# A change to a kernel

A Trainium2 kernel in raw Bass. Each change is traced through the code before it is run; then its result is given, and at the end why.

## The inputs

From the reference program:

~~~python
D_MODEL = 1024
BATCH = 1
SEQ = 512
DEPTH = 1
MEM_LEN = 256
HEAD_DIM = 64
A_HEADS = 8
A_KV_HEADS = 2
A_HALF_WIN = 128
B_HEADS = 8
B_BRANCHES = ((128, 1), (512, 4), (2048, 16))
MIX_WIDTH = (A_HEADS + B_HEADS) * HEAD_DIM
IN_SIZES = (A_HEADS * HEAD_DIM, A_KV_HEADS * HEAD_DIM, A_KV_HEADS * HEAD_DIM,
            B_HEADS * HEAD_DIM, B_HEADS * HEAD_DIM, B_HEADS * HEAD_DIM)
N_BUCKETS = 32
MAX_DISTANCE = 1024
X_HEADS = 4
X_HEAD_DIM = D_MODEL // X_HEADS
N_GROUPS = 4
EXPERTS_PER_GROUP = 8
TOP_K = 2
D_EXPERT = 512
ALPHA = (2.0 * DEPTH) ** 0.25
BETA = (8.0 * DEPTH) ** -0.25
LN_EPS = 1e-5
NEG = -1e30
kernel_name = "hybrid_dilated_window_moe_encoder"
~~~

The reference program's inputs, by name, type and shape:

~~~text
x: float32 [1, 512, 1024]
mem: float32 [1, 256, 1024]
ln_in_g: float32 [1024]
ln_in_b: float32 [1024]
w_in: float32 [1, 1024, 2304]
rel_bias: float32 [32, 16]
sink_a: float32 [1, 8]
norm_a_g: float32 [1, 512]
norm_b_g: float32 [1, 512]
w_out: float32 [1, 1024, 1024]
ln1_g: float32 [1, 1024]
ln1_b: float32 [1, 1024]
xq: float32 [1, 1024, 1024]
xkv: float32 [1, 1024, 2048]
xo: float32 [1, 1024, 1024]
ln2_g: float32 [1, 1024]
ln2_b: float32 [1, 1024]
w_group: float32 [1, 1024, 4]
b_group: float32 [1, 4]
w_router: float32 [1, 1024, 32]
b_router: float32 [1, 32]
w_gate: float32 [1, 4, 8, 1024, 512]
w_up: float32 [1, 4, 8, 1024, 512]
w_down: float32 [1, 4, 8, 512, 1024]
ln3_g: float32 [1, 1024]
ln3_b: float32 [1, 1024]
~~~

## The kernel

This version passes the check below. Parts that the changes do not touch are left out, as marked.

~~~python
from contextlib import ExitStack
import concourse.bass as bass
from concourse import mybir
F32 = mybir.dt.float32
F32R = mybir.dt.float32r
BF16 = mybir.dt.bfloat16
I32 = mybir.dt.int32
U32 = mybir.dt.uint32
ALU = mybir.AluOpType
ACT = mybir.ActivationFunctionType
AX = mybir.AxisListType.X
P = 128
D = 1024
KC = D // P
SEQ = 512
NT = SEQ // P
MEM = 256
MT = MEM // P
HD = 64
XH, XD = 4, 256
NG, EG = 4, 8
# ... lines 22 to 28 left out
HALF = 64
# ... lines 30 to 48 left out
def job_of(name, i):
    return JOBS[name][i]
def evacs(engine, job):
    return sum(letter in (engine, "B") for letter in EVAC[:job + 1])
# ... lines 53 to 57 left out
PIECES = 4
POOL_SLABS = ["xv1", "xq0", "xo1"]
PAIRS = [("A", j) for j in range(4)] + [("B", j) for j in range(4)]
def head_of(pair, hb):
    group, j = PAIRS[pair]
# ... lines 63 to 67 left out
def build(nc, x, mem, ln_in_g, ln_in_b, w_in, rel_bias, sink_a, norm_a_g, norm_b_g, w_out, ln1_g, ln1_b,
# ... lines 69 to 81 left out
    with ExitStack() as ctx:
        def sb(name, shape, dt=F32):
            return ctx.enter_context(nc.sbuf_tensor(name, shape, dt))
        def sem(name):
            return ctx.enter_context(nc.semaphore(name))
        PS = ctx.enter_context(nc.psum_tensor("PS", [P, 8, 512], F32))
# ... lines 88 to 104 left out
        H = sb("H", [P, NT, D])
        aT_hi = parts("aT_hi", 6 * UNIT, 4096)[:, :].rearrange("p (k s) -> p k s", k=KC)
        h2T = R2[:, :].rearrange("p (k s) -> p k s", k=KC)
        Y = R2[:, :].rearrange("p (t f) -> p t f", t=NT)
        comb = units[:, 0:8 * D].rearrange("p (t r f) -> p t r f", t=NT, r=2)
# ... lines 110 to 124 left out
        lnG = sb("lnG", [P, D])
        kaT = lambda g: Q[:, 2048:2560] if g == 0 else lnG[:, 0:512]
        lnB = sb("lnB", [P, D])
# ... lines 128 to 136 left out
        nsink = sb("nsink", [P, 8])
        gains = sb("gains", [P, KC])
        stats = sb("stats", [P, NT, 2, 6])
        meanvar = sb("meanvar", [P, NT, 2])
        rstd = sb("rstd", [P, NT])
        half_neg = sb("half_neg", [P, 8])
        nmax = sb("nmax", [P, 64])
        rsum = sb("rsum", [P, 64])
        rinv = sb("rinv", [P, 64])
        sinkx = sb("sinkx", [P, 8])
# ... lines 147 to 181 left out
        gatew = sb("gatew", [P, NT, 2])
# ... lines 183 to 186 left out
        before = sb("before", [P, P], BF16)
# ... lines 188 to 192 left out
        small_in, gain_in, table_in = map(sem, ["small_in", "gain_in", "table_in"])
        mem_in = [sem(f"mem_in{t}") for t in range(MT)]
        x_in = [sem(f"x_in{t}") for t in range(NT)]
        lng_in = [sem(f"lng_in{i}") for i in range(4)]
        slab_in = [sem(f"slab_in{i}") for i in range(STAGES)]
        first_in = [sem(f"first_in{c}") for c in range(PIECES)]
        hi_ok, lo_dve, lo_pool = map(sem, ["hi_ok", "lo_dve", "lo_pool"])
        ident_ok = sem("ident_ok")
        consts_ok = sem("consts_ok")
        job_done = sem("job_done")
        evac_act = sem("evac_act")
        evac_dve = sem("evac_dve")
        bias_out = sem("bias_out")
        toep_a_in = sem("toep_a_in")
        toep_b_in = [sem(f"toep_b_in{i}") for i in range(4)]
        var_ok, rstd_ok, h_ok = map(sem, ["var_ok", "rstd_ok", "h_ok"])
        s_done, l_done, e_done, t_done, pv_done = map(sem, ["s_done", "l_done", "e_done", "t_done", "pv_done"])
        pt_act, pt_dve = map(sem, ["pt_act", "pt_dve"])
        pair_ok, pair_turned = map(sem, ["pair_ok", "pair_turned"])
        sinkd_ok, sinke_ok, y_ok = map(sem, ["sinkd_ok", "sinke_ok", "y_ok"])
        ssq_ok, rms_ok, yn_ok = map(sem, ["ssq_ok", "rms_ok", "yn_ok"])
        xs_done, xm_done, xe_done, xp_done, xt_done = map(sem, ["xs_done", "xm_done", "xe_done", "xp_done", "xt_done"])
        xpt_act, xpt_dve, xpv_done, xo_act, xo_dve = map(sem, ["xpt_act", "xpt_dve", "xpv_done", "xo_act", "xo_dve"])
        dve_chain, pool_chain, act_chain = map(sem, ["dve_chain", "pool_chain", "act_chain"])
        out_done = sem("out_done")
        router_in = sem("router_in")
        gate_in = [sem(f"gate_in{u}") for u in range(2)]
        gate_w2_in = sem("gate_w2_in")
        up_in = [sem(f"up_in{u}") for u in range(2)]
        down_in = [sem(f"down_in{u}") for u in range(2)]
        part_ok, rest_ok = map(sem, ["part_ok", "rest_ok"])
        parts_act = sem("parts_act")
        logits_done, gexp_in, gexp_ok, chosen_ok, pos_done, table_ok = map(
            sem, ["logits_done", "gexp_in", "gexp_ok", "chosen_ok", "pos_done", "table_ok"])
        pick_ok, idxmm_done, idx_ok, sidx_ok = map(sem, ["pick_ok", "idxmm_done", "idx_ok", "sidx_ok"])
        row_out = [sem(f"row_out{u}") for u in range(2)]
        ht_done, hidt_ok = map(sem, ["ht_done", "hidt_ok"])
        gu_done, silu_ok, hid_ok, down_done, ya_ok, yd_ok, rows_done, rows_ok, xt2_done, xgt_ok = (
            [sem(f"{name}{s}") for s in range(2)]
            for name in ("gu_done", "silu_ok", "hid_ok", "down_done", "ya_ok", "yd_ok", "rows_done", "rows_ok",
# ... lines 233 to 239 stand in the diff
            eng.wait_ge(evac_dve, evacs("D", job))
        def first_pair(p):
            return isinstance(p, int) and p == 0
        def from_halves(s):
            return PS[:, 2 + s, :].rearrange("p (c b s) -> p c b s", c=4, b=2)
        def col_of(p, u):
            return slice(2 * p + u, 2 * p + u + 1) if isinstance(p, int) else bass.ds(p * 2 + u, 1)
# ... lines 247 to 250 left out
        def piece(ap, s, c):
            n = KC // PIECES
# ... lines 253 to 256 left out
        def lo_written(eng, name, pieces=PIECES):
            mine = [x for x in SLABS if (x in POOL_SLABS) == (name in POOL_SLABS)]
            eng.wait_ge(lo_pool if name in POOL_SLABS else lo_dve, PIECES * mine.index(name) + pieces)
# ... lines 260 to 264 left out
        def _(sp):
            for t in range(MT):
                sp.dma_start(memR[:, t, :], mem[0, P * t:P * t + P, :]).then_inc(mem_in[t], 16)
            def load_slab(s):
# ... lines 269 to 271 left out
                if s == "xq0":
# ... lines 273 to 275 left out
                elif i == 0:
                    for c in range(PIECES):
# ... lines 278 to 282 left out
            for t in range(NT):
                sp.dma_start(H[:, t, :], x[0, P * t:P * t + P, :]).then_inc(x_in[t], 16)
            sp.dma_start(lnG[:, :], ln_in_g.rearrange("(a f) -> a f", a=1).partition_broadcast(P)).then_inc(lng_in[0], 16)
            sp.dma_start(lnB[:, :], ln_in_b.rearrange("(a f) -> a f", a=1).partition_broadcast(P)).then_inc(lng_in[0], 16)
# ... lines 287 to 289 left out
            sp.wait_ge(evac_dve, evacs("D", job_of("bias", 1)))
# ... lines 291 to 294 left out
            sp.dma_start(nsink[:, :], sink_a.partition_broadcast(P)).then_inc(small_in, 16)
# ... lines 296 to 309 left out
            sp.wait_ge(job_done, LAST["xq1"] + 1)
# ... lines 311 to 320 left out
            def load_pair(pair, expert):
                for u in range(2):
                    for s in range(2):
                        sp.wait_ge(gu_done[s], pair * 2 + (u - 1))
                    if not (isinstance(pair, int) and (pair, u) == (1, 0)):
                        sp.dma_start(gate_w(u), gate_src[bass.ds(expert + u, 1)].rearrange("a p k n -> p (a k) n")).then_inc(gate_in[u], 16)
                    sp.dma_start(up_w(u), up_src[bass.ds(expert + u, 1)].rearrange("a p k n -> p (a k) n")).then_inc(up_in[u], 16)
                    for s in range(2):
                        sp.wait_ge(down_done[s], pair * 2 + (u - 1))
# ... lines 330 to 336 left out
                with sp.Fori(NE // 2, pairs, NE // 2) as base:
                    with sp.Fori(0, NE // 2) as p:
                        load_pair(base + p, p * 2)
            for u in range(2):
# ... lines 341 to 351 stand in the diff
        def _(pool):
            chain = [0]
            def link(ins):
                chain[0] += 1
                ins.then_inc(pool_chain, 1)
                pool.wait_ge(pool_chain, chain[0])
            link(nc.gpsimd.memset(ident[:, :], 0.0))
# ... lines 359 to 366 left out
            link(nc.gpsimd.memset(ones[:, :], 1.0))
            nc.gpsimd.affine_select(out=before[:, :], in_=ones[:, :], compare_op=ALU.is_gt, fill=0.0, base=0,
                                    pattern=[[1, P]], channel_multiplier=-1).then_inc(consts_ok, 1)
            pool.wait_ge(consts_ok, 1)
            def layer_rstd(n):
                t = n % NT
# ... lines 373 to 381 stand in the diff
            for n in range(NT):
                layer_rstd(n)
            split_lo("xv1")
            for g in range(2):
                pool.wait_ge(ssq_ok, NT * (g + 1))
                part = slice(NT * g, NT * g + NT)
                link(nc.gpsimd.tensor_scalar(rms[:, part], ssq[:, part], 1.0 / 512, EPS, ALU.mult, ALU.add))
                nc.gpsimd.tensor_tensor(rms[:, part], rms[:, part], half_neg[:, part], ALU.pow).then_inc(rms_ok, 1)
            def h2_parts(t):
                pool.wait_ge(parts_act, 2 * t + 1)
                nc.gpsimd.tensor_tensor(rest, H[:, t, :], h2_part(0)[:, t, :], ALU.subtract).then_inc(rest_ok, 1)
                pool.wait_ge(rest_ok, t + 1)
# ... lines 394 to 401 stand in the diff
                if t >= 2:
                    h2_parts(t - 2)
                layer_rstd(2 * NT + t)
            h2_parts(2)
# ... lines 406 to 411 left out
            nc.gpsimd.tensor_scalar(H[:, :, :].rearrange("p t f -> p (t f)"), H[:, :, :].rearrange("p t f -> p (t f)"),
                                    ALPHA, None, ALU.mult).then_inc(alpha_ok, 1)
# ... lines 414 to 423 left out
                    with pool.Else():
                        scatter(u, HALF)
            visits(0)
            with pool.Fori(1, pairs) as p:
# ... lines 428 to 441 stand in the diff
            act.dma_start(onehot, bucket_onehot).then_inc(table_in, 16)
            act.dma_start(maskrow, band_mask).then_inc(table_in, 16)
            def load_norm(i, g, b):
                act.wait_ge(h_ok, NT * i)
                act.dma_start(lnG[:, :], g.partition_broadcast(P)).then_inc(lng_in[i], 16)
                act.dma_start(lnB[:, :], b.partition_broadcast(P)).then_inc(lng_in[i], 16)
            def job_copy(job, dst, src, scale=1.0):
                act.wait_ge(job_done, job + 1)
                nc.scalar.activation(dst, src, ACT.Copy, scale=scale).then_inc(evac_act, 1)
            def my_jobs(name):
                return [i for i, job in enumerate(JOBS[name]) if EVAC[job] == "A"]
            def split_hi(name):
# ... lines 454 to 458 left out
                for c in range(PIECES):
                    if i == 0:
                        act.wait_ge(first_in[c], 16)
                    if name in ("wo0", "wo1"):
                        for k in range(2 * c, 2 * c + 2):
                            last = nc.scalar.activation(slab_hi(i)[:, k, :], slab(name)[:, k, :], ACT.Copy,
                                                        scale=gains[:, k:k + 1])
                    else:
                        last = nc.scalar.activation(piece(slab_hi(i), name, c), piece(slab(name), name, c), ACT.Copy)
                    last.then_inc(hi_ok, 1)
            def tile_hi(name, i, dst, backwards=False):
                job = job_of(name, i)
                act.wait_ge(job_done, job + 1)
                nc.scalar.activation(half_tile(dst, i, backwards), PS[:, BANK[job], :].rearrange("p (c s) -> p c s", c=4),
                                     ACT.Copy).then_inc(evac_act, 1)
# ... lines 474 to 515 left out
            for m in range(34):
                if m < 32:
                    for n in (2 * m, 2 * m + 1):
                        w = P * len(keys_of(n // 8, (n // 2) % 4))
                        act.wait_ge(l_done, n + 1)
                        nc.scalar.activation(prob(n % 4)[:, 0:w], prob(n % 4)[:, 0:w], ACT.Exp, bias=nmax[:, n:n + 1],
                                             scale=-1.0, accum_out=rsum[:, n:n + 1]).then_inc(e_done, 1)
                if 1 <= m <= 32:
# ... lines 524 to 528 left out
                    nc.scalar.activation(probT(n % 4)[:, 0:w], PS[:, 4 + n % 2, 0:w], ACT.Copy).then_inc(pt_act, 1)
                if m >= 5 and (m - 2) % 4 == 3 and PAIRS[(m - 2) // 4][0] == "A":
                    act.wait_ge(sinkd_ok, (m - 2) // 4 + 1)
                    nc.scalar.activation(sinkx[:, :], sinkx[:, :], ACT.Exp).then_inc(sinke_ok, 1)
                if m % 4 == 1 and m >= 5:
                    pair = m // 4 - 1
                    act.wait_ge(pv_done, 4 * pair + 4)
                    if pair:
                        act.wait_ge(pair_turned, pair)
                    nc.scalar.activation(pairT, PS[:, 6 + pair % 2, :], ACT.Copy).then_inc(pair_ok, 1)
                if m == 19:
                    act.wait_ge(y_ok, 4)
# ... lines 541 to 545 left out
            act.wait_ge(y_ok, 8)
# ... lines 547 to 553 left out
                tile_hi("h1T", i, aT_hi)
# ... lines 555 to 559 left out
            def o_copy(h):
                for c in range(2):
                    act.wait_ge(xpv_done, 2 * h + c + 1)
                    nc.scalar.activation(yT_hi[:, 2 * h + c, :], PS[:, 6 + c, :], ACT.Copy).then_inc(xo_act, 1)
# ... lines 564 to 572 left out
            def turned(h):
# ... lines 574 to 576 left out
                nc.scalar.activation(xprobT[:, h % 2, 0, :], PS[:, 4, :], ACT.Copy).then_inc(xpt_act, 1)
# ... lines 578 to 595 left out
            def h2_parts(t):
                act.wait_ge(h_ok, 2 * NT + t + 1)
                nc.scalar.activation(h2_part(0)[:, t, :], H[:, t, :], ACT.Copy).then_inc(parts_act, 1)
                act.wait_ge(rest_ok, t + 1)
                nc.scalar.activation(h2_part(1)[:, t, :], rest, ACT.Copy).then_inc(parts_act, 1)
# ... lines 601 to 614 left out
            def rows_of(s, count):
                act.wait_ge(rows_done[s], count)
                nc.scalar.activation(xg(s), PS[:, 2 + s, :], ACT.Copy).then_inc(rows_ok[s], 1)
            def xgt_of(u, s, count):
                act.wait_ge(xt2_done[s], count)
                dst = xgT(u).rearrange("p (b c) s -> p c b s", b=2)[:, :, :, HALF * s:HALF * s + HALF]
                nc.scalar.activation(dst, from_halves(s), ACT.Copy).then_inc(xgt_ok[s], 1)
# ... lines 622 to 632 left out
            def visits(p):
                for u in range(2):
# ... lines 635 to 639 left out
                    def y_left(s):
                        act.wait_ge(down_done[s], p * 2 + (u + 1))
                        nc.scalar.activation(yrow(u)[HALF * s:HALF * s + HALF, 0:512], PS[0:HALF, 5 + s, :],
                                             ACT.Copy).then_inc(ya_ok[s], 1)
# ... lines 644 to 662 left out
                        y_left(1)
                    with act.Else():
                        act.sem_inc(ya_ok[1], 1)
            visits(0)
# ... lines 667 to 675 stand in the diff
            def link(ins):
                chain[0] += 1
                ins.then_inc(dve_chain, 1)
                dve.wait_ge(dve_chain, chain[0])
            def my_jobs(name):
                return [i for i, job in enumerate(JOBS[name]) if EVAC[job] == "D"]
            def job_copy(job, dst, src, scale=1.0):
                dve.wait_ge(job_done, job + 1)
                if scale == 1.0:
                    nc.vector.tensor_copy(dst, src).then_inc(evac_dve, 1)
                else:
                    nc.vector.tensor_scalar(dst, src, scale, None, ALU.mult).then_inc(evac_dve, 1)
            def norm_stats(n):
                t = n % NT
                if n < NT:
                    dve.wait_ge(x_in[t], 16)
                for c in range(2):
                    last = nc.vector.bn_stats(stats[:, t, c, :], H[:, t, 512 * c:512 * c + 512])
                link(last)
                nc.vector.bn_aggr(meanvar[:, t, :], stats[:, t, :, :].rearrange("p c s -> p (c s)")).then_inc(var_ok, 1)
            def norm_apply(n):
                t = n % NT
                dve.wait_ge(var_ok, n + 1)
                dve.wait_ge(lng_in[n // NT], 32)
                link(nc.vector.scalar_tensor_tensor(H[:, t, :], H[:, t, :], meanvar[:, t, 0:1], lnG[:, :],
                                                    ALU.subtract, ALU.mult))
                dve.wait_ge(rstd_ok, n + 1)
                nc.vector.scalar_tensor_tensor(H[:, t, :], H[:, t, :], rstd[:, t:t + 1], lnB[:, :],
                                               ALU.mult, ALU.add).then_inc(h_ok, 1)
            def split_lo(name):
                i = SLABS.index(name)
                for c in range(PIECES):
                    dve.wait_ge(hi_ok, PIECES * i + c + 1)
                    if name in ("wo0", "wo1"):
                        for k in range(2 * c, 2 * c + 2):
                            last = nc.vector.scalar_tensor_tensor(slab_lo(i)[:, k, :], slab(name)[:, k, :], gains[:, k:k + 1],
                                                                  slab_hi(i)[:, k, :].bitcast(F32), ALU.mult, ALU.subtract)
                    else:
                        last = nc.vector.tensor_tensor(piece(slab_lo(i), name, c), piece(slab(name), name, c),
                                                       piece(slab_hi(i), name, c).bitcast(F32), ALU.subtract)
                    last.then_inc(lo_dve, 1)
            def tile_lo(name, i, hi, lo, backwards=False):
                job = job_of(name, i)
                dve.wait_ge(job_done, job + 1)
                dve.wait_ge(evac_act, evacs("A", job))
                nc.vector.tensor_tensor(half_tile(lo, i, backwards), PS[:, BANK[job], :].rearrange("p (c s) -> p c s", c=4),
                                        half_tile(hi, i, backwards).bitcast(F32), ALU.subtract).then_inc(evac_dve, 1)
# ... lines 723 to 725 left out
            for i in my_jobs("xk"):
# ... lines 727 to 729 left out
                if i == 3:
                    for t in range(NT):
                        norm_stats(t)
                if i == 5:
                    norm_apply(0)
                    split_lo("xv0")
                if i == 7:
                    norm_apply(1)
            dve.wait_ge(table_in, 48)
            for i in range(2):
                job = job_of("bias", i)
                dve.wait_ge(job_done, job + 1)
                nc.vector.scalar_tensor_tensor(biasrow[:, 512 * i:512 * i + 512], PS[0:16, BANK[job], :], -1.0,
                                               maskrow[:, 512 * i:512 * i + 512], ALU.mult, ALU.add).then_inc(evac_dve, 1)
            norm_apply(2)
            norm_apply(3)
            for i in my_jobs("xv"):
# ... lines 747 to 750 left out
                if i == 1:
                    for j in range(4):
                        tile_lo("hT", j, aT_hi, aT_lo)
                    split_lo("qa")
            dve.wait_ge(small_in, 16)
            link(nc.vector.tensor_scalar(nsink[:, :], nsink[:, :], -1.0, None, ALU.mult))
            for i in my_jobs("qa"):
                job_copy(job_of("qa", i), flipped(qaT[:, i, :]), tiles(PS[:, BANK[job_of("qa", i)], :]), -HD ** -0.5)
                if i == 1:
                    split_lo("kava")
            split_lo("qb")
            job_copy(job_of("va", 0), va.rearrange("p t f -> p (t f)"), PS[:, BANK[job_of("va", 0)], :])
            for i in my_jobs("qb"):
                job_copy(job_of("qb", i), flipped(qbT[:, i, :]), tiles(PS[:, BANK[job_of("qb", i)], :]), -HD ** -0.5)
                if i == 1:
                    split_lo("kb")
            for i in my_jobs("kb"):
                job_copy(job_of("kb", i), kbT[:, i, :], PS[:, BANK[job_of("kb", i)], :])
                if i == 1:
                    split_lo("vb")
            for i in my_jobs("vb"):
# ... lines 772 to 778 stand in the diff
                        keys = keys_of(pair, tile)
                        w = P * len(keys)
                        x0 = TZ0 + P * (keys[0] - tile)
                        q = 2 * pair + hb
                        head = head_of(pair, hb)
                        if pair < 4:
# ... lines 785 to 792 left out
                        nc.vector.tensor_tensor_reduce(
                            out=prob(n % 4)[:, 0:w], in0=PS[:, n % 4, 0:w], in1=bias, scale=1.0,
                            scalar=nsink[:, head:head + 1] if head < 8 else 3e38, op0=ALU.add, op1=ALU.min,
                            accum_out=nmax[:, n:n + 1]).then_inc(l_done, 1)
                if 1 <= m <= 32:
                    n = 2 * (m - 1) + 1
                    w = P * len(keys_of(n // 8, (n // 2) % 4))
                    dve.wait_ge(t_done, n + 1)
                    if n >= 4:
# ... lines 802 to 826 stand in the diff
                        nc.vector.tensor_scalar(Y[:, t, 0:512], Y[:, t, 0:512], rms[:, t:t + 1], None,
# ... lines 828 to 833 stand in the diff
                                        ALU.mult).then_inc(yn_ok, 1)
# ... lines 835 to 855 stand in the diff
                job_copy(job_of("xq", i), xqT[:, i, :], PS[:, BANK[job_of("xq", i)], :], -XD ** -0.5)
            q_copy(1)
            split_lo("xq1")
            q_copy(3)
            def o_copy(h):
                for c in range(2):
                    dve.wait_ge(xo_act, 2 * h + c + 1)
                    nc.vector.tensor_tensor(aT_lo[:, 2 * h + c, :], PS[:, 6 + c, :], yT_hi[:, 2 * h + c, :].bitcast(F32),
                                            ALU.subtract).then_inc(xo_dve, 1)
# ... lines 865 to 869 left out
            def divided(h):
                for u in (2 * h, 2 * h + 1):
                    dve.wait_ge(xe_done, 2 * u + 2)
                    link(nc.vector.reciprocal(xrinv[:, 2 * u:2 * u + 2], xrsum[:, 2 * u:2 * u + 2]))
                    for i in range(2):
                        row = xprob(h)[:, 2 * (u % 2) + i, :]
                        nc.vector.tensor_scalar(row, row, xrinv[:, 2 * u + i:2 * u + i + 1], None, ALU.mult).then_inc(xp_done, 1)
# ... lines 877 to 887 left out
            split_lo("xo0")
# ... lines 889 to 894 left out
                if h + 2 < XH:
                    divided(h + 2)
            o_copy(XH - 1)
            def h2_copy(i):
# ... lines 899 to 909 stand in the diff
            tt, ts, stt = nc.vector.tensor_tensor, nc.vector.tensor_scalar, nc.vector.scalar_tensor_tensor
            reduce = nc.vector.tensor_reduce
            dve.wait_ge(router_in, 64)
            dve.wait_ge(logits_done, NT)
            link(tt(lg, PS[:, 4, 0:NT * NR].rearrange("p (t c) -> p t c", t=NT),
                    router_b[:, :].unsqueeze(1).to_broadcast([P, NT, NR]), ALU.add))
            gl, el = lg[:, :, 0:NG], lg[:, :, NG:NR]
            def first_of(dst, values, n, top, at):
                link(reduce(top, values, AX, ALU.max))
                link(tt(dst, values, over(top, n), ALU.is_equal))
                link(stt(dst, dst, -100.0, iota_e[:, 0:n].unsqueeze(1).to_broadcast([P, NT, n]), ALU.mult, ALU.add))
                link(reduce(at, dst, AX, ALU.min))
                link(tt(dst, dst, over(at, n), ALU.is_equal))
            first_of(gsel, gl, NG, small[:, 0, :], small[:, 1, :])
            tt(gexp, gl, over(small[:, 0, :], NG), ALU.subtract).then_inc(gexp_in, 1)
            link(ts(tmp[:, :, 0:NG], gsel, -1.0, BIG, ALU.add, ALU.mult))
            group = lambda ap: ap.unsqueeze(3).to_broadcast([P, NT, NG, EG])
            by_group = lambda ap: ap.rearrange("p t (g e) -> p t g e", g=NG)
            link(tt(by_group(es), by_group(el), group(gsel), ALU.mult))
            link(tt(by_group(es), by_group(es), group(tmp[:, :, 0:NG]), ALU.add))
            first_of(first, es, NE, small[:, 2, :], small[:, 1, :])
            link(stt(es, first, -3 * BIG, es, ALU.mult, ALU.add))
            first_of(second, es, NE, small[:, 3, :], small[:, 1, :])
            link(tt(chosen, first, second, ALU.add))
            nc.vector.engine_nop().then_inc(chosen_ok, 1)
            tt(small[:, 4, :], small[:, 3, :], small[:, 2, :], ALU.subtract).then_inc(gexp_in, 1)
            link(stt(tmp, second, 2.0, first, ALU.mult, ALU.add))
            link(nc.vector.tensor_copy(rankJ.rearrange("p t (l e) -> p t l e", e=NE),
                                       tmp.unsqueeze(2).to_broadcast([P, NT, LEVELS + 1, NE])))
            dve.wait_ge(pos_done, 1)
            link(stt(tmp, PS[:, 5, 0:P].rearrange("p (t c) -> p t c", t=NT), 1.0, chosen, ALU.add, ALU.mult))
            link(ts(posJ[:, :, 0:NE], tmp, -1.0, None, ALU.add))
            def pick_rows(u, col):
                for t in range(NT):
                    ts(pick(u)[:, t, :], iota_s[:, :], posJ[:, t, col], None, ALU.is_equal)
                    last = ts(ranked(u)[:, t, :], iota_s[:, :], posJ[:, t, col], rankJ[:, t, col], ALU.is_equal, ALU.mult)
                last.then_inc(pick_ok, 1)
            pick_rows(0, slice(0, 1))
            counts = PS[0:1, 5, P:P + NE]
            for level in range(LEVELS + 1):
                ts(countJ[:, NE * level:NE * level + NE], counts, -1.0 * P * level, 0.0, ALU.add, ALU.max)
# ... lines 951 to 954 left out
            ts(n_pairs, lev[:, 1:2], NE / 2, None, ALU.mult).then_inc(table_ok, 1)
# ... lines 956 to 959 left out
            def tokens_of_slots(u, wait_for):
# ... lines 961 to 964 left out
                wait_for(ts(idxf[:, 1:2], idx[:, 2:3], 1.0 * P, None, ALU.mult))
                wait_for(tt(idxf[:, 1:2], idxf[:, 1:2], idx[:, 1:2], ALU.add))
                wait_for(stt(idxf[:, 4:5], idxf[:, 1:2], idxf[:, 0:1], idxf[:, 2:3], ALU.mult, ALU.add))
                tt(sidx_next[:, u:u + 1], idxf[:, 4:5], idxf[:, 3:4], ALU.add).then_inc(idx_ok, 1)
# ... lines 969 to 976 left out
            tt(gatew[:, :, 1], gatew[:, :, 0], small[:, 4, :], ALU.mult).then_inc(gatew_ok, 1)
# ... lines 978 to 980 left out
            def visits(p):
                for u in range(2):
# ... lines 983 to 994 left out
                    def gated(s):
                        dve.wait_ge(silu_ok[s], p * 2 + (u + 1))
                        tt(hid[HALF * s:HALF * s + HALF, :], silu[HALF:P, s, :], PS[HALF:P, s, :],
                           ALU.mult).then_inc(hid_ok[s], 1)
# ... lines 999 to 1015 left out
                    with dve.Else():
                        dve.sem_inc(yd_ok[1], 1)
            visits(0)
            with dve.Fori(1, pairs) as p:
# ... lines 1020 to 1030 stand in the diff
                before = [j for j in range(job) if BANK[j] == BANK[job]]
                if before and EVAC[before[-1]] == "A":
                    pe.wait_ge(evac_act, evacs("A", before[-1]))
                elif before:
                    pe.wait_ge(evac_dve, evacs("D", before[-1]))
# ... lines 1036 to 1039 left out
            def product(dst, lhs, rhs, first_of=None, chunks=(0, KC)):
                for k in range(*chunks):
                    if first_of and k % (KC // PIECES) == 0:
                        lo_written(pe, first_of, k * PIECES // KC + 1)
                    (l_hi, l_lo), (r_hi, r_lo) = lhs(k), rhs(k)
                    nc.tensor.matmul(dst, l_hi, r_hi, start=(k == 0), stop=False)
                    nc.tensor.matmul(dst, l_hi, r_lo, start=False, stop=False)
                    last = nc.tensor.matmul(dst, l_lo, r_hi, start=False, stop=(k == KC - 1))
                return last
            def weight_columns(name, c):
                i, cols = SLABS.index(name), slice(P * c, P * c + P)
                return lambda k: (slab_hi(i)[:, k, cols], slab_lo(i)[:, k, cols])
            def weight_rows(name, cols=slice(0, 512)):
# ... lines 1053 to 1056 left out
            def act_rows(hi, lo, cols=slice(None)):
# ... lines 1058 to 1065 left out
            for c in range(PIECES):
                for i in range(4):
                    last = product(PS[:, BANK[job_of("xk", i)], 0:MEM], weight_columns("xk0", i), act_rows(memT_hi, memT_lo),
                                   "xk0", (2 * c, 2 * c + 2))
                    if c == PIECES - 1:
# ... lines 1071 to 1082 left out
            for i in range(4):
# ... lines 1084 to 1087 left out
                if i in (1, 2):
                    for j in range(4 * i - 4, 4 * i):
                        pe.wait_ge(h_ok, j // 2 + 1)
# ... lines 1091 to 1093 left out
            def from_columns(job, name, c):
                free(job)
                product(PS[:, BANK[job], :], weight_columns(name, c), act_rows(aT_hi, aT_lo),
                        name if c == 0 else None).then_inc(job_done, 1)
# ... lines 1098 to 1113 left out
            def scores(n):
                pair, tile, hb = n // 8, (n // 2) % 4, n % 2
                group, j = PAIRS[pair]
                qT, kT = (qaT[:, j, :], kaT(j // 2)) if group == "A" else (qbT[:, j, :], kbT[:, j, :])
                keys = keys_of(pair, tile)
                rows = slice(HD * hb, HD * hb + HD)
# ... lines 1120 to 1123 left out
            def turn(n):
                keys = keys_of(n // 8, (n // 2) % 4)
                pe.wait_ge(e_done, n + 1)
# ... lines 1127 to 1131 left out
            def values(r):
                pair, tile = r // 4, r % 4
                group, j = PAIRS[pair]
                keys = keys_of(pair, tile)
                pe.wait_ge(pt_act, r + 1)
                pe.wait_ge(pt_dve, r + 1)
                if tile == 0 and pair >= 2:
                    pe.wait_ge(y_ok, pair - 1)
                for c, key in enumerate(keys):
                    for hb in range(2):
                        rows = slice(HD * hb, HD * hb + HD)
                        v = va[:, key, HD * (j // 2):HD * (j // 2) + HD] if group == "A" else vb[:, key, P * j + HD * hb:P * j + HD * hb + HD]
                        last = nc.tensor.matmul(PS[rows, 6 + pair % 2, P * tile:P * tile + P], v,
                                                probT((2 * r + hb) % 4)[:, P * c:P * c + P],
                                                start=(c == 0), stop=(c == len(keys) - 1))
                last.then_inc(pv_done, 1)
            def turn_pair(pair):
                pe.wait_ge(pair_ok, pair + 1)
# ... lines 1150 to 1156 stand in the diff
                if 1 <= m <= 32:
                    turn(2 * m - 2)
                    turn(2 * m - 1)
                if 2 <= m <= 33:
                    values(m - 2)
                if m % 4 == 2 and m >= 6:
                    turn_pair(m // 4 - 1)
            def transpose_y(i):
                pe.wait_ge(yn_ok, i + 1)
                if i >= 4:
                    pe.wait_ge(y_ok, 8)
                free(job_of("yT", i))
                transposes(job_of("yT", i), Y[:, i % 4, 512 * (i // 4):512 * (i // 4) + 512])
            def transpose_h(name, i, norm):
                pe.wait_ge(h_ok, NT * norm + i // 2 + 1)
                free(job_of(name, i))
                transposes(job_of(name, i), H[:, i // 2, 512 * (i % 2):512 * (i % 2) + 512])
            def dense_out(name, i, slab_name, hi, lo, chunks=(0, KC)):
                job = job_of(name, i)
                if chunks[0] == 0:
                    free(job)
                last = product(PS[:, BANK[job], :], act_columns(hi, lo, i % 4), weight_rows(slab_name), slab_name, chunks)
                if chunks[1] == KC:
# ... lines 1180 to 1190 stand in the diff
            for i in range(4, 7):
                dense_out("mix", i, "wo1", yT_hi, yT_lo)
            for i in range(4):
                transpose_h("h1T", i, 1)
            dense_out("mix", 7, "wo1", yT_hi, yT_lo)
            waits_evac(pe, job_of("h1T", 3))
            for half in range(2):
                cols = slice(256 * half, 256 * half + 256)
                for i in range(4):
                    job = job_of("xq", i)
                    if half == 0:
                        free(job)
# ... lines 1203 to 1211 stand in the diff
                    if h >= 2:
                        pe.wait_ge(xe_done, 2 * (u - 4) + 2)
                    for i in range(2):
                        tile = 2 * (u % 2) + i
# ... lines 1216 to 1230 left out
            def turn_x(h):
                pe.wait_ge(xp_done, 4 * h + 4)
                if h:
                    pe.wait_ge(xpt_act, h)
                    pe.wait_ge(xpt_dve, h)
                for mt in range(MT):
                    for i in range(NT):
# ... lines 1238 to 1247 stand in the diff
            xscores(2)
            turn_x(1)
            xvalues(0)
            xscores(3)
# ... lines 1252 to 1257 left out
            for i in range(4):
                dense_out("xo", i, "xo0", yT_hi, aT_lo, (0, 6))
            pe.wait_ge(xo_dve, 2 * XH)
            for i in range(4):
                dense_out("xo", i, "xo0", yT_hi, aT_lo, (6, KC))
            for i in range(4, 7):
                dense_out("xo", i, "xo1", yT_hi, aT_lo)
# ... lines 1265 to 1272 left out
            dense_out("xo", 7, "xo1", yT_hi, aT_lo)
# ... lines 1274 to 1420 left out
~~~

## The check

Each version is built for the chip and then run in the instruction-level simulator with its race detector on. The run must end, and the outputs must be finite and agree with the reference within bounds. A version can fail by a data race, a semaphore race, a deadlock, NaN or inf, wrong values, a read of memory that it has not written, or a refusal by the build. The simulator fills memory that was never written with NaN and refuses most reads of bytes that still belong to an earlier tile. The race detector takes semaphore waits and drains, with what follows from them, as order. Queue order serves between TensorE's matmuls and transposes, except in the row-tile case below; on another engine it does not order a compute instruction's write after an earlier compute instruction's read, whatever the distance. It also counts as data races, when nothing orders them, two engines on one PSUM bank and 32-partition quadrant, reads included; two matmuls from different row tiles of one tiling mode into one bank and quadrant; and two Pool instructions in which different Q7 cores both read or both write the same 16 partitions, the cores being counted from each operand's start partition. A wait on an engine's compute instruction covers its earlier compute instructions. Most reads of SBUF or PSUM bytes last written under another tensor's name are refused, padding included.

## Change 1, to the kernel above

~~~diff
--- before.py
+++ after.py
@@ -233,7 +233,8 @@
                          "xt2_done", "xgt_ok"))
         dve_loop, alpha_ok, comb_ok, comb_used, pool_turn, gatew_ok, weighed_ok = map(
             sem, ["dve_loop", "alpha_ok", "comb_ok", "comb_used", "pool_turn", "gatew_ok", "weighed_ok"])
-        comb_in = [sem(f"comb_in{t}") for t in range(NT)]
+        gain_ok, scaled_ok, shift_ok = map(sem, ["gain_ok", "scaled_ok", "shift_ok"])
+        comb_in = [[sem(f"comb_in{r}_{t}") for t in range(NT)] for r in range(2)]
         block = ctx.enter_context(nc.Block())
         def waits_evac(eng, job):
             eng.wait_ge(evac_act, evacs("A", job))
@@ -341,11 +342,15 @@
                 sp.wait_ge(row_out[u], pairs * 16)
             y_src = y_dram.rearrange("(r t p) f -> t p r f", r=2, p=P)
             for t in range(NT):
-                sp.dma_start(comb[:, t], y_src[t]).then_inc(comb_in[t], 16)
+                for r in range(2):
+                    sp.dma_start(comb[:, t, r], y_src[t, :, r]).then_inc(comb_in[r][t], 16)
                 if t < 2:
                     sp.dma_start((lnG, lnB)[t][:, :], (ln3_g, ln3_b)[t].partition_broadcast(P)).then_inc(lng_in[3], 16)
             for t in range(NT):
-                sp.wait_ge(h_ok, 3 * NT + t + 1)
+                if t < 2:
+                    sp.wait_ge(shift_ok, t + 1)
+                else:
+                    sp.wait_ge(h_ok, 3 * NT + t - 1)
                 sp.dma_start(out[0, P * t:P * t + P, :], H[:, t, :]).then_inc(out_done, 16)
             sp.wait_ge(out_done, 16 * NT)
         @block.gpsimd
@@ -373,9 +378,9 @@
                 pool.wait_ge(var_ok, n + 1)
                 link(nc.gpsimd.tensor_scalar(rstd[:, t:t + 1], meanvar[:, t, 1:2], EPS, None, ALU.add))
                 nc.gpsimd.tensor_tensor(rstd[:, t:t + 1], rstd[:, t:t + 1], half_neg[:, 0:1], ALU.pow).then_inc(rstd_ok, 1)
-            def split_lo(name):
+            def split_lo(name, pieces=range(PIECES)):
                 i = SLABS.index(name)
-                for c in range(PIECES):
+                for c in pieces:
                     pool.wait_ge(hi_ok, PIECES * i + c + 1)
                     nc.gpsimd.tensor_tensor(piece(slab_lo(i), name, c), piece(slab(name), name, c),
                                             piece(slab_hi(i), name, c).bitcast(F32), ALU.subtract).then_inc(lo_pool, 1)
@@ -394,8 +399,10 @@
                 pool.wait_ge(parts_act, 2 * t + 2)
                 nc.gpsimd.tensor_tensor(h2_part(2)[:, t, :], rest, h2_part(1)[:, t, :], ALU.subtract).then_inc(part_ok, 1)
                 pool.wait_ge(part_ok, t + 1)
-            split_lo("xq0")
-            for n in range(NT, 2 * NT):
+            split_lo("xq0", range(0, 2))
+            layer_rstd(NT)
+            split_lo("xq0", range(2, PIECES))
+            for n in range(NT + 1, 2 * NT):
                 layer_rstd(n)
             split_lo("xo1")
             for t in range(NT):
@@ -428,14 +435,21 @@
                 visits(p)
             pool.sem_inc(pool_turn, 1)
             def first_output(t):
-                pool.wait_ge(weighed_ok, t + 1)
+                pool.wait_ge(weighed_ok, t - 1)
                 nc.gpsimd.tensor_tensor(H[:, t, :], H[:, t, :], comb[:, t, 0, :], ALU.add).then_inc(comb_ok, 1)
+            def shift(t):
+                pool.wait_ge(scaled_ok, t + 1)
+                nc.gpsimd.tensor_tensor(H[:, t, :], H[:, t, :], lnB[:, :], ALU.add).then_inc(shift_ok, 1)
             pool.wait_ge(alpha_ok, 1)
-            first_output(0)
-            for t in range(NT):
-                if t + 1 < NT:
-                    first_output(t + 1)
-                layer_rstd(3 * NT + t)
+            pool.wait_ge(lng_in[3], 32)
+            layer_rstd(3 * NT)
+            shift(0)
+            first_output(2)
+            layer_rstd(3 * NT + 1)
+            first_output(3)
+            shift(1)
+            layer_rstd(3 * NT + 2)
+            layer_rstd(3 * NT + 3)
         @block.scalar
         def _(act):
             act.dma_start(relb[:, :], rel_bias).then_inc(table_in, 16)
@@ -667,9 +681,13 @@
             with act.Fori(1, pairs) as p:
                 visits(p)
             act.wait_ge(gatew_ok, 1)
-            for t in range(NT):
-                act.wait_ge(comb_in[t], 16)
-                nc.scalar.activation(comb[:, t, 0, :], comb[:, t, 0, :], ACT.Copy, scale=gatew[:, t, 0:1]).then_inc(weighed_ok, 1)
+            for t in range(2):
+                act.wait_ge(rstd_ok, 3 * NT + t + 1)
+                act.wait_ge(gain_ok, t + 1)
+                nc.scalar.activation(H[:, t, :], H[:, t, :], ACT.Copy, scale=rstd[:, t:t + 1]).then_inc(scaled_ok, 1)
+                act.wait_ge(comb_in[0][t + 2], 16)
+                nc.scalar.activation(comb[:, t + 2, 0, :], comb[:, t + 2, 0, :], ACT.Copy,
+                                     scale=gatew[:, t + 2, 0:1]).then_inc(weighed_ok, 1)
         @block.vector
         def _(dve):
             chain = [0]
@@ -772,7 +790,26 @@
                 job_copy(job_of("vb", i), vb[:, i, :], PS[:, BANK[job_of("vb", i)], :])
                 if i == 1:
                     split_lo("wo0")
-            for m in range(35):
+            def divide(pair):
+                group, j = PAIRS[pair]
+                part = slice(8 * pair, 8 * pair + 8)
+                dve.wait_ge(e_done, 8 * pair + 8)
+                if group == "A":
+                    sk = nsink[:, 2 * j:2 * j + 2].unsqueeze(1).to_broadcast([P, NT, 2])
+                    if pair:
+                        dve.wait_ge(sinke_ok, pair)
+                    nc.vector.tensor_tensor(sinkx[:, :].rearrange("p (i b) -> p i b", b=2),
+                                            nmax[:, part].rearrange("p (i b) -> p i b", b=2), sk,
+                                            ALU.subtract).then_inc(sinkd_ok, 1)
+                    dve.wait_ge(sinke_ok, pair + 1)
+                    link(nc.vector.tensor_tensor(rsum[:, part], rsum[:, part], sinkx[:, :], ALU.add))
+                dst = Y[:, :, P * pair:P * pair + P].rearrange("p t (b d) -> p t b d", b=2)
+                link(nc.vector.reciprocal(rinv[:, part], rsum[:, part]))
+                dve.wait_ge(pair_turned, pair + 1)
+                inv = rinv[:, part].rearrange("p (i b) -> p i b", b=2).unsqueeze(3).to_broadcast([P, NT, 2, HD])
+                nc.vector.tensor_tensor(dst, PS[:, 6 + pair % 2, :].rearrange("p (i b d) -> p i b d", b=2, d=HD),
+                                        inv, ALU.mult).then_inc(y_ok, 1)
+            for m in range(34):
                 if m < 32:
                     for n in (2 * m, 2 * m + 1):
                         pair, tile, hb = n // 8, (n // 2) % 4, n % 2
@@ -802,25 +839,7 @@
                         dve.wait_ge(pv_done, n // 2 - 1)
                     nc.vector.tensor_copy(probT(n % 4)[:, 0:w], PS[:, 4 + n % 2, 0:w]).then_inc(pt_dve, 1)
                 if m >= 6 and m % 4 == 2:
-                    pair = (m - 6) // 4
-                    group, j = PAIRS[pair]
-                    part = slice(8 * pair, 8 * pair + 8)
-                    dve.wait_ge(e_done, 8 * pair + 8)
-                    if group == "A":
-                        sk = nsink[:, 2 * j:2 * j + 2].unsqueeze(1).to_broadcast([P, NT, 2])
-                        if pair:
-                            dve.wait_ge(sinke_ok, pair)
-                        nc.vector.tensor_tensor(sinkx[:, :].rearrange("p (i b) -> p i b", b=2),
-                                                nmax[:, part].rearrange("p (i b) -> p i b", b=2), sk,
-                                                ALU.subtract).then_inc(sinkd_ok, 1)
-                        dve.wait_ge(sinke_ok, pair + 1)
-                        link(nc.vector.tensor_tensor(rsum[:, part], rsum[:, part], sinkx[:, :], ALU.add))
-                    dst = Y[:, :, P * pair:P * pair + P].rearrange("p t (b d) -> p t b d", b=2)
-                    link(nc.vector.reciprocal(rinv[:, part], rsum[:, part]))
-                    dve.wait_ge(pair_turned, pair + 1)
-                    inv = rinv[:, part].rearrange("p (i b) -> p i b", b=2).unsqueeze(3).to_broadcast([P, NT, 2, HD])
-                    nc.vector.tensor_tensor(dst, PS[:, 6 + pair % 2, :].rearrange("p (i b d) -> p i b d", b=2, d=HD),
-                                            inv, ALU.mult).then_inc(y_ok, 1)
+                    divide(m // 4 - 1)
                 if m == 22:
                     dve.wait_ge(rms_ok, 1)
                     for t in range(NT):
@@ -828,6 +847,7 @@
                                                 ALU.mult).then_inc(yn_ok, 1)
             for i in range(4):
                 tile_lo("yT", i, yT_hi, yT_lo, backwards=True)
+            divide(7)
             dve.wait_ge(rms_ok, 2)
             for t in range(NT):
                 nc.vector.tensor_scalar(Y[:, t, 512:1024], Y[:, t, 512:1024], rms[:, NT + t:NT + t + 1], None,
@@ -835,21 +855,28 @@
             for i in range(4, 8):
                 tile_lo("yT", i, yT_hi, yT_lo, backwards=True)
             split_lo("wo1")
-            def residual(name, i, norm):
+            def residual(name, i):
                 job, hf, t = job_of(name, i), i // 4, i % 4
                 cols = slice(512 * hf, 512 * hf + 512)
                 dve.wait_ge(job_done, job + 1)
                 nc.vector.scalar_tensor_tensor(H[:, t, cols], H[:, t, cols], ALPHA, PS[:, BANK[job], :], ALU.mult,
                                                ALU.add).then_inc(evac_dve, 1)
-                if hf:
-                    dve.wait_ge(evac_dve, evacs("D", job))
-                    norm_stats(NT * norm + t)
-                    norm_apply(NT * norm + t)
-            for i in range(7):
-                residual("mix", i, 1)
+            def norm(n):
+                norm_stats(n)
+                norm_apply(n)
+            for i in range(4):
+                residual("mix", i)
+            for i in range(4, 7):
+                residual("mix", i)
+                if i < 6:
+                    dve.wait_ge(evac_dve, evacs("D", job_of("mix", i)))
+                    norm(NT + i - 4)
             for i in range(4):
                 tile_lo("h1T", i, aT_hi, aT_lo)
-            residual("mix", 7, 1)
+            norm(NT + 2)
+            residual("mix", 7)
+            dve.wait_ge(evac_dve, evacs("D", job_of("mix", 7)))
+            norm(NT + 3)
             for i in range(4, 8):
                 tile_lo("h1T", i, aT_hi, aT_lo)
             def q_copy(i):
@@ -899,11 +926,14 @@
                 if EVAC[job_of("h2T", i)] == "D":
                     job_copy(job_of("h2T", i), half_tile(h2T, i),
                              PS[:, BANK[job_of("h2T", i)], :].rearrange("p (c s) -> p c s", c=4))
-            for i in range(7):
-                residual("xo", i, 2)
-            for i in range(4):
-                h2_copy(i)
-            residual("xo", 7, 2)
+            for i in range(8):
+                residual("xo", i)
+                if i >= 4:
+                    dve.wait_ge(evac_dve, evacs("D", job_of("xo", i)))
+                    norm(2 * NT + i - 4)
+                if i == 6:
+                    for j in range(4):
+                        h2_copy(j)
             for i in range(4, 8):
                 h2_copy(i)
             over = lambda ap, n: ap.unsqueeze(2).to_broadcast([P, NT, n])
@@ -1020,11 +1050,22 @@
                 visits(p)
             dve.wait_ge(gatew_ok, 1)
             for t in range(NT):
-                dve.wait_ge(comb_ok, t + 1)
+                if t < 2:
+                    dve.wait_ge(alpha_ok, 1)
+                    dve.wait_ge(comb_in[0][t], 16)
+                    link(stt(H[:, t, :], comb[:, t, 0, :], gatew[:, t, 0:1], H[:, t, :], ALU.mult, ALU.add))
+                else:
+                    dve.wait_ge(comb_ok, t - 1)
+                dve.wait_ge(comb_in[1][t], 16)
                 stt(H[:, t, :], comb[:, t, 1, :], gatew[:, t, 1:2], H[:, t, :], ALU.mult, ALU.add).then_inc(comb_used, 1)
                 dve.wait_ge(comb_used, t + 1)
                 norm_stats(3 * NT + t)
-                norm_apply(3 * NT + t)
+                if t < 2:
+                    dve.wait_ge(var_ok, 3 * NT + t + 1)
+                    dve.wait_ge(lng_in[3], 32)
+                    stt(H[:, t, :], H[:, t, :], meanvar[:, t, 0:1], lnG[:, :], ALU.subtract, ALU.mult).then_inc(gain_ok, 1)
+                else:
+                    norm_apply(3 * NT + t)
         @block.tensor
         def _(pe):
             def free(job):
@@ -1150,7 +1191,7 @@
                 for t in range(NT):
                     last = nc.tensor.transpose(PS[:, 6 + pair % 2, P * t:P * t + P], pairT[:, P * t:P * t + P], ident[:, :])
                 last.then_inc(pair_turned, 1)
-            for m in range(35):
+            for m in range(34):
                 if m < 32:
                     scores(2 * m)
                     scores(2 * m + 1)
@@ -1180,11 +1221,13 @@
                     last.then_inc(job_done, 1)
             for i in range(4):
                 transpose_y(i)
+            turn_pair(7)
             waits_evac(pe, job_of("yT", 3))
             for i in range(4):
                 dense_out("mix", i, "wo0", yT_hi, yT_lo, (0, 4))
-            for i in range(4, 8):
-                transpose_y(i)
+                if i == 2:
+                    for j in range(4, 8):
+                        transpose_y(j)
             waits_evac(pe, job_of("yT", 7))
             for i in range(4):
                 dense_out("mix", i, "wo0", yT_hi, yT_lo, (4, KC))
@@ -1203,9 +1246,10 @@
                     last = product(PS[:, BANK[job], cols], weight_columns("xq0", i), act_rows(aT_hi, aT_lo, cols), "xq0")
                     if half:
                         last.then_inc(job_done, 1)
+                    elif i == 2:
+                        for j in range(4, 8):
+                            transpose_h("h1T", j, 1)
                 if half == 0:
-                    for i in range(4, 8):
-                        transpose_h("h1T", i, 1)
                     waits_evac(pe, job_of("h1T", 7))
             def xscores(h):
                 for u in (2 * h, 2 * h + 1):
@@ -1238,10 +1282,11 @@
                         last = nc.tensor.transpose(PS[:, 4 + mt, P * i:P * i + P],
                                                    xprob(h)[:, i, P * mt:P * mt + P], ident[:, :])
                 last.then_inc(xt_done, 1)
+            from_columns(job_of("xq", 4), "xq1", 0)
             waits_evac(pe, job_of("xq", 3))
             xscores(0)
             xscores(1)
-            for i in range(4):
+            for i in range(1, 4):
                 from_columns(job_of("xq", 4 + i), "xq1", i)
             waits_evac(pe, job_of("xq", 7))
             turn_x(0)
~~~

### Trace

1. The hunks in order, facts only.
- Semaphores: `gain_ok, scaled_ok, shift_ok` are new, and `comb_in` becomes 2 x 4.
- SP: one `comb` load per (t, r); the output stores wait on `shift_ok` for t<2 and on `h_ok` 13 and 14 for t=2,3.
- Pool: `split_lo` takes a piece range; `layer_rstd(4)` moves between pieces 1 and 2 of xq0; the tail is rewritten with `first_output(2)`, `first_output(3)`, `shift(0)`, `shift(1)`.
- ACT tail: scales H tiles 0,1 by `rstd` and comb tiles 2,3 by `gatew`.
- DVE: `divide` is factored out, pair 7 moves behind `tile_lo("yT", 0..3)`; `residual` loses its wait and norm, which callers now write; the output loop splits at t<2.
- PE: the attention loop ends at 33, `turn_pair(7)` follows `transpose_y(0..3)`, `transpose_y(4..7)` and `transpose_h("h1T", 4..7)` move inside loops at i==2, and xq job 4 goes before `xscores(0)`.

2. Output tail, can it hang? DVE t=0 waits `alpha_ok` 1 and `comb_in[0][0]`, adds both rows, raises `comb_used` to 1 and `var_ok` to 13, then `gain_ok` to 1. Pool `layer_rstd(12)` raises `rstd_ok` to 13. ACT t=0 waits `rstd_ok` 13 and `gain_ok` 1, raises `scaled_ok` to 1, then scales comb tile 2 and raises `weighed_ok` to 1. Pool `shift(0)` needs `scaled_ok` 1; `first_output(2)` waits `t - 1` = 1 and gives `comb_ok` 1. `layer_rstd(13)` gives `rstd_ok` 14, which ACT t=1 needs, giving `weighed_ok` 2; `first_output(3)` waits 2. DVE t=2 waits `comb_ok` 1, t=3 waits 2. No cycle.

3. Do the stores use the right counts? Three earlier norms leave `h_ok` at 12. Tiles 0,1 no longer raise it; tiles 2,3 bring 13 and 14. SP waits `3 * NT + t - 1`, which is 13 and 14. Tiles 0,1 wait `shift_ok` 1 and 2. The counts agree. `norm_apply(14)` waits `var_ok` 15, also right. Gain, scale and shift on H tile 0 are each behind a semaphore of the previous writer.

4. Are the new operands legal? Pool touches only H, comb and lnB in SBUF. ACT takes a [P,1] `rstd` scale. `y_src[t, :, r]` of "t p r f" leaves [P, D], matching `comb[:, t, r]`. Pool reads lnB after `lng_in[3]` 32, the full count of the two loads. These close.

5. Pool xq0 split. Pieces 0,1, then `layer_rstd(4)`, then 2,3: the `lo_pool` total and order stay the same. The rstd for tile 0 now needs fewer `hi_ok` increments first, while tile 1 needs what was needed before. No new wait in this direction.

6. `divide(7)`. ACT at m=33 computes pair 33//4-1 = 7 and raises `pair_ok` to 8 after `pair_turned` 7. PE at m=30 turned pair 6, so 7 is reached. PE then runs `transpose_y(0..3)`, `turn_pair(7)`. DVE runs `tile_lo` for yT 0..3, then `divide(7)` on `pair_turned` 8. Would ACT produce the yT high halves before its `act.wait_ge(y_ok, 8)`? DVE's `tile_lo` needs `evac_act`, so the other placement would hang. The lines around that wait are left out; nothing printed decides it. Whether `pairT` shares bytes with `yT_hi`, and BANK for yT, are also not printed.

7. PE transposes inside i==2 loops. `transpose_y(4)` needs `yn_ok` 5, after `divide(7)` on DVE, whose turn is already issued. The mix jobs raise `job_done` only at chunk end KC, so the job order stays yT 4..7, then mix 0. For xq, `job_done` rises in half 1 only, so h1T 4..7 still precede. Bank 3's opening `free` comes later but its predecessor is unchanged. xq job 4 before `xscores(0)` keeps the job order; it needs the DVE `split_lo("xq1")`, whose only printed predecessor is `q_copy(1)`, on a finished job. No cycle in the printed lines.

8. `residual` and its norms. The removed block held `dve.wait_ge(evac_dve, evacs("D", job))` before `norm_stats` for every hf=1 job. The replacements:
- mix 4 and mix 5: `if i < 6:` keeps the wait, then norm(4), norm(5).
- mix 6: the guard is false, so neither wait nor norm.
- After `tile_lo("h1T", 0..3)`: `norm(NT + 2)` with no wait.
- mix 7: `dve.wait_ge(evac_dve, evacs("D", job_of("mix", 7)))`, then norm(7).
- xo 4..7: each has the wait.

9. What does norm(6) read? t = 6 % 4 = 2, n is not below 4, so there is no `x_in` wait. `bn_stats` reads `H[:, 2, 0:512]` and `H[:, 2, 512:1024]`. `residual("mix", 6)` has hf = 1, t = 2 and writes `H[:, 2, 512:1024]`. This is a write then a read on DVE with no direct wait. The Trainium skill's VectorE page says that the drain does not make a same-engine read after write safe, and distance is no semaphore to the detector.

10. Is there an indirect order? The instructions between are four `tile_lo` calls. Each waits `job_done` of its h1T job and `evac_act` of ACT's high half. ACT's `tile_hi` waits `job_done` only. On PE, `transpose_h("h1T", i, 1)` waits `h_ok` 5 or 6. Those are increments by norm(4) and norm(5), both issued before residual 6, so they do not cover it. `free` could cover it only if some h1T 0..3 follows mix 6 directly in its bank; BANK is not printed. PE issues these transposes right after mix 6, so such a bank reuse would stall it on that evacuation. The `evac_dve` increments of `tile_lo` are not awaited on DVE. `norm_stats` links only after both `bn_stats` were issued. No printed wait orders the pair.

11. Remaining: xo. `norm(10)` at i==6 comes behind its evac wait, then `h2_copy(0..3)`, then xo 7. That is the old order. The mix 7 wait covers residual 6 only after norm(6) has read.

12. Weighing. The tail counts and new operands close. Open but undecided are the ACT position of its yT copies and the aliases. The one fault that the printed lines show is the dropped wait between `residual("mix", 6)` and `bn_stats` of H tile 2, which the race detector should report unless an unseen bank reuse orders it. The forecast is a data race on H.

Verdict before the run: it fails with a data race (chance of passing: 23 in 100).

### Result

The version failed with a data race.

~~~text
RaceCondition: Single-core race (core 0)
READ(H) without proper synchronization with prior op WRITE(H) which is DVE instruction #315, but this READ is only synchronized with DVE instructions through #314.
Prior Instruction I-2093 : DVE TensorScalarPtr wait:S[job_done]>=59 out=[dt.float32@H_set+2560:[[4096, 128], [1, 512]]] in=[dt.float32@H_set+2560:[[4096, 128], [1, 512]], 1.189207115002721, dt.float32@PS_set+1024:[[4096, 128], [1, 512]]] op0=AluOpType.mult reverse0=False op1=AluOpType.add reverse1=False apply_transpose=False is_tensor_scalar_addr=False is_scalar_tensor_tensor=True is_tensor_tensor_scan=False negate_second_output=False  update:S[evac_dve]++1
Current Instruction I-2107 : DVE BNStats out=[dt.float32@stats_set+30:[[48, 128], [1, 6]]] in=[dt.float32@H_set+2560:[[4096, 128], [1, 512]]]  update:S[dve_chain]++1
~~~

## Trying a fix

Steps 8 to 10 found it. Write I-2093 is `residual("mix", 6)` on H+2560, tile 2's second half (2 * 1024 + 512); read I-2107 is norm(6)'s second `bn_stats`, into stats+30. The `i < 6` guard dropped its `evac_dve` wait; a repair restores that and leaves the norm late.

~~~diff
--- before.py
+++ after.py
@@ -869,6 +869,6 @@
             for i in range(4, 7):
                 residual("mix", i)
+                dve.wait_ge(evac_dve, evacs("D", job_of("mix", i)))
                 if i < 6:
-                    dve.wait_ge(evac_dve, evacs("D", job_of("mix", i)))
                     norm(NT + i - 4)
             for i in range(4):
~~~

The wait stands directly behind residual 6, where the earlier kernel had it, with the same count, and precedes the four `tile_lo` increments, so these are ordered after it. Norm 6 keeps its new place. No increment is added, and residual 6 depends on nothing behind the wait, so it brings no deadlock. The other moved norms have their waits. A second fault in the cross-attention or the rewritten tail could still show, though their printed counts close. Chance of passing: 77 in 100.

The patched version passed the check.

The run confirms the cause and shows no second fault in the simulator; it was not run on a chip. The patch cures the fault for the check and keeps norm(6) behind the four `tile_lo` calls. It gives up their issue before residual 6 has completed; the same wait just before `norm(NT + 2)` would keep that by the code. The other hunks passed together, so no single one is proven alone.

## Why change 1 failed

The deciding rule comes from the check: its race detector takes semaphore waits and drains as order, and queue order serves between TensorE's matmuls and transposes, except between two matmuls from different row tiles of one tiling mode into one bank and quadrant, and so does not order this pair on DVE. Before the change, `residual` itself waited for its own `evac_dve` increment in every hf = 1 job, ahead of `norm_stats`.

The Trainium skill's VectorE page measures stale reads between consecutive operations and says that one intervening DVE operation removes them. Here four `tile_lo` operations and the first `bn_stats` stand between.

On a chip. Only the checker objects to this; by the code and the pages no harm to the result on a chip follows (not run).

The trace in hindsight. The forecast of a data race on H was right. Steps 8 to 10 decided it; steps 8 and 9 hold.

Step 7 is false where it says "whose only printed predecessor is `q_copy(1)`": `tile_lo("h1T", i, aT_hi, aT_lo)` for i = 4..7 is also printed before `split_lo("xq1")`.

Step 10 is too narrow where it says that `free` could cover the write "only if some h1T 0..3 follows mix 6 directly in its bank": an h1T job that follows another of h1T 0..3 in its bank would wait for that job's `tile_lo`, whose `evac_dve` count includes residual 6. Step 10 also left the unprinted BANK open; the message, which has the read ordered only through the instruction before the write, settles that no bank reuse ordered the pair. Step 6 left the place of ACT's yT copies and the aliases open; the patched version, which keeps those hunks and passes, settles them for the simulator.

To carry over. When a wait and its consumer are moved out of a shared helper to several callers, pair each DVE access with the later DVE access that conflicts with it on the same bytes and name the semaphore wait or drain, direct or through other engines, that orders them, above all where a guard skips one iteration.
